# A change to a kernel

A Trainium2 kernel in raw Bass. Each change is traced through the code before it is run; then its result is given, and at the end why.

## The inputs

From the reference program:

~~~python
D_MODEL = 2048
BATCH = 1
SEQ = 256
DEPTH = 1
DEC_BATCH = 8
DEC_SEQ = 16
PAST_LEN = 256
CHUNK = 64
D_POOL = D_MODEL // 4
POOL_WINDOWS = (2, 4, 8, 16)
N_POOL_GROUPS = len(POOL_WINDOWS)
POOL_GROUP = D_POOL // N_POOL_GROUPS
POOL_HIST = max(POOL_WINDOWS) - 1
D_ATTN = D_MODEL - D_POOL
HEAD_DIM = 64
V_DIM = 2 * HEAD_DIM
N_HEADS = D_ATTN // V_DIM
ROT_DIM = HEAD_DIM // 4
ROPE_THETA = 500000.0
Q_BLOCK = 128
D_IN = D_POOL + 3 * D_ATTN
PEER_HEADS = 8
N_KEYS = 128
N_EXPERTS = N_KEYS * N_KEYS
D_KEY = 256
D_HALF = D_KEY // 2
PEER_TOPK = 16
PEER_BLOCK = 128
EPS = 1e-6
kernel_name = "hybrid_pool_diffattn_peer_stream_step"
_drawn_inputs = setup_inputs
def setup_inputs(seed: int = 0) -> dict:
    key = jax.random.key(seed)
    ks = jax.random.split(key, 24)
    f32 = jnp.float32
    nrm = lambda k, shp: jax.random.normal(k, shp, f32)
    return {
        "x_prompt": nrm(ks[0], (BATCH, SEQ, D_MODEL)),
        "x_sample": nrm(ks[1], (DEC_BATCH, DEC_SEQ, D_MODEL)),
        "cache_k": nrm(ks[2], (DEPTH, DEC_BATCH, PAST_LEN, N_HEADS, 2, HEAD_DIM)),
        "cache_v": nrm(ks[3], (DEPTH, DEC_BATCH, PAST_LEN, N_HEADS, V_DIM)),
        "state_pool": nrm(ks[4], (DEPTH, DEC_BATCH, POOL_HIST, D_POOL)),
        "norm1_g": 1.0 + 0.02 * nrm(ks[5], (DEPTH, D_MODEL)),
        "w_in": nrm(ks[6], (DEPTH, D_MODEL, D_IN)) * D_MODEL ** -0.5,
        "w_pool": nrm(ks[7], (DEPTH, N_POOL_GROUPS, POOL_GROUP, POOL_GROUP)) * POOL_GROUP ** -0.5,
        "pool_scale": 1.0 + 0.02 * nrm(ks[8], (DEPTH, D_POOL)),
        "q_norm_g": 1.0 + 0.02 * nrm(ks[9], (DEPTH, HEAD_DIM)),
        "k_norm_g": 1.0 + 0.02 * nrm(ks[10], (DEPTH, HEAD_DIM)),
        "lambda_q1": 0.1 * nrm(ks[11], (DEPTH, HEAD_DIM)),
        "lambda_k1": 0.1 * nrm(ks[12], (DEPTH, HEAD_DIM)),
        "lambda_q2": 0.1 * nrm(ks[13], (DEPTH, HEAD_DIM)),
        "lambda_k2": 0.1 * nrm(ks[14], (DEPTH, HEAD_DIM)),
        "subln_g": 1.0 + 0.02 * nrm(ks[15], (DEPTH, V_DIM)),
        "w_out": nrm(ks[16], (DEPTH, D_MODEL, D_MODEL)) * D_MODEL ** -0.5,
        "norm2_g": 1.0 + 0.02 * nrm(ks[17], (DEPTH, D_MODEL)),
        "w_pq": nrm(ks[18], (DEPTH, D_MODEL, PEER_HEADS * D_KEY)) * D_MODEL ** -0.5,
        "sub_keys": nrm(ks[19], (DEPTH, 2, N_KEYS, D_HALF)) * D_HALF ** -0.5,
        "u_tab": nrm(ks[20], (DEPTH, N_EXPERTS, D_MODEL)) * D_MODEL ** -0.5,
        "v_tab": nrm(ks[21], (DEPTH, N_EXPERTS, D_MODEL)) * PEER_HEADS ** -0.5,
    }
def setup_inputs(seed=0):
    import zlib
    import numpy as np
    out = dict(_drawn_inputs(seed))
    spreads = {}
    factors = {'pool_scale': 50.08, 'q_norm_g': 2.983, 'subln_g': 36.058, 'norm2_g': 19.117}
    for name, (base, spread) in spreads.items():
        noise = np.random.default_rng([zlib.crc32(name.encode()), seed]).standard_normal(out[name].shape)
        drawn = base * np.exp(spread * noise) if base else spread * noise
        out[name] = __import__('jax').numpy.asarray(drawn.astype(out[name].dtype))
    for name, factor in factors.items():
        out[name] = (out[name] * factor).astype(out[name].dtype)
    return out
~~~

## The kernel

This version passes the check below. Parts that the changes do not touch are left out, as marked.

~~~python
import math
from contextlib import ExitStack
import numpy as np
import concourse.bass as bass
from concourse import mybir
P = 128
D = 2048
KC = D // P
SEQ, DEC_B, DEC_S, PAST = 256, 8, 16, 256
NT = (SEQ + DEC_B * DEC_S) // P
T = NT * P
DPOOL, DATT, HEADS, HD, VD = 512, 1536, 12, 64, 128
# ... lines 13 to 16 left out
PH, TOPK, NKEY = 8, 16, 128
# ... lines 18 to 21 left out
W = 512
# ... lines 23 to 25 left out
N_WIN, N_WOUT, N_WPQ = 40, 16, 16
BASE_POOL = 36
BASE_WOUT = N_WIN
BASE_WPQ = BASE_WOUT + N_WOUT
BASE_U = BASE_WPQ + N_WPQ
BASE_V = BASE_U
N_SWEEPS, N_PARTS = 5, 13
SWEEPS_AT = {6: (0, 1), 7: (2, 3), 8: (4,), 10: (5, 6), 11: (7, 8), 12: (9,), 14: (10, 11), 15: (12, 13)}
# ... lines 34 to 40 left out
TU = SEQ
DOTS = PH * TOPK
LAST_DOT = 124
NUB = 3
UR = 4
# ... lines 46 to 57 left out
VS = 4
# ... lines 59 to 89 left out
def hybrid_layer(nc, I, O):
    F32, F32R, U32 = mybir.dt.float32, mybir.dt.float32r, mybir.dt.uint32
    ALU, ACT, AX = mybir.AluOpType, mybir.ActivationFunctionType, mybir.AxisListType
    ds = bass.ds
    ctx = ExitStack()
    with ctx:
# ... lines 96 to 99 left out
        def at(name, kb, shape, dt=F32):
            return nc.alloc_sbuf_tensor_at(name, shape, dt, offset=base + int(kb * KB))
        xTh = at("xT_hi", 0, [P, KC, T], F32R)
        xTl = at("xT_lo", 24, [P, KC, T], F32R)
        ringH = at("ring_hi", 48, [P, 2, D], F32R)
        ringL = at("ring_lo", 64, [P, 2, D], F32R)
        raw = at("raw", 80, [P, 2, D])
# ... lines 107 to 109 left out
        MX, WK = 101.5, 149.5
# ... lines 111 to 162 left out
        hist = at("pool_hist", WK + 42, [P, W])
        wpl = at("w_pool", WK + 44, [P, 4, P])
        hh = at("h", WK, [P, NT, D])
        scores = at("scores", MX, [P, NT, D])
# ... lines 167 to 171 left out
        rootB = at("roots", WK + 56.5, [P, SEQ])
# ... lines 173 to 180 left out
        bi = at("best_index", WK + 40, [P, PH, 16], U32)
        bhl = at("best_hl", WK + 40.5, [P, 2, PH, 16], U32)
        bhf = at("best_hl_f", WK + 55.5, [P, 2, PH, 16])
# ... lines 184 to 190 stand in the diff
        adot = at("a_dots", MX + 47.5, [P, DOTS])
        zero = at("zeros", WK + 56.5, [P, TD])
        gt = at("g_tile", MX, [P, 2, 2, TD])
        at_ = at("a_tile", MX + 4, [P, 2, 2, TD])
# ... lines 195 to 204 stand in the diff
        pS = [psum[:, 1:3, 0:P], psum[:, 1:3, P:3 * P]]
        Gd = nc.dram_tensor("g_dense", (P, P, TD), F32, kind="Internal").ap()
        Ad = nc.dram_tensor("a_dense", (P, P, TU), F32, kind="Internal").ap()
# ... lines 208 to 215 left out
        hi_done, lo_done, split_used = sem("hi_done"), sem("lo_done"), sem("split_used")
        n_sq, n_rt, n_ready, tr_ready, tr_hi, tr_free = (sem(x) for x in "n_sq n_rt n_ready tr_ready tr_hi tr_free".split())
        gain_turn, gain_ev = sem("gain_turned"), sem("gain_ready")
        dg_ready, root_bc, root_ev, u_scaled = (sem(x) for x in "dg_ready root_bc root_ev u_scaled".split())
# ... lines 220 to 224 left out
        p_tr, p_qkT, p_S, p_mx, p_exp, p_W, p_WT, p_WTe, p_o, p_oe = (sem("p_" + x) for x in "tr qkT S mx exp W WT WTe o oe".split())
# ... lines 226 to 232 left out
        key_in, key_tr, key_ev, qT_rdy, qT_ev, sc_rdy, sc_ev = (sem(x) for x in "key_in key_tr key_ev qT_rdy qT_ev sc_rdy sc_ev".split())
        best_rdy, best_exp, rt_ready = (sem(x) for x in "best_rdy best_exp rt_ready".split())
        g_zero, g_scat = sem("g_zeroed"), sem("g_scattered")
        u_in = [sem(f"u_in{i}") for i in range(UR)]
        u_turn, u_hi_done, u_lo_done, u_used, gelu_done = (sem(x) for x in "u_turn u_hi u_lo u_used gelu_done".split())
        a_store = [sem("a_store0"), sem("a_store1")]
        ag_in = [sem("ag_in0"), sem("ag_in1")]
        v_in = [sem(f"v_in{i}") for i in range(VS)]
# ... lines 241 to 243 left out
        dot_done, dot_gelu = sem("dot_done"), sem("dot_gelu")
        w_mult, wh_done, wl_done, z_done, acc_done, y_done = (sem(x) for x in "w_mult wh_done wl_done z_done acc_done y_done".split())
        y_out = sem("y_out")
# ... lines 247 to 253 stand in the diff
                eng.wait_ge(proj_ready, blk * 2 + (t + 1))
            else:
                eng.wait_ge(split_used, n_last + 3)
# ... lines 257 to 259 left out
        def _(sp):
            def load(n, slot, parts, free):
                sp.wait_ge(free[0], free[1])
                for dst, src in parts:
                    sp.dma_start(dst, src).then_inc(raw_ready[slot], 16)
            def weight_step(n, slot, w, kq, cols):
                load(n, slot, [(raw[:, slot, k * W:(k + 1) * W], w[(kq * KQ + k) * P:(kq * KQ + k + 1) * P, cols])
                               for k in range(KQ)], (lo_done, n + 1))
            with sp.Fori(0, NG) as g:
                for s in range(12):
                    if s == 1:
                        sp.wait_ge(x_in[NT - 1], 16)
                    blk, kq = divmod(s, 4)
                    weight_step(g * 12 + s, s % 2, I["w_in"][0], kq, ds(g * GW + DPOOL + blk * DATT, W))
            for kq in range(4):
                weight_step(BASE_POOL + kq, kq % 2, I["w_in"][0], kq, ds(0, W))
            for nb in range(4):
                for i, kq in enumerate(W_OUT_ORDER):
                    weight_step(nb * 4 + (BASE_WOUT + i), i % 2, I["w_out"][0], kq, slice(nb * W, (nb + 1) * W))
            with sp.Fori(0, 4) as nb:
# ... lines 280 to 306 stand in the diff
                sp.dma_start(gt[:, par, :, :], Gd[ds(j * 2, 2), :, :].rearrange("q p t -> p q t")).then_inc(ag_in[par], 16)
                sp.dma_start(at_[:, par, :, :], Ad[ds(j * 2, 2), :, 0:TD].rearrange("q p t -> p q t")).then_inc(ag_in[par], 16)
# ... lines 309 to 326 stand in the diff
                for par in range(2):
                    sp.wait_ge(w_mult, it * 2 + (par - 1))
                    v_routes(it * 2 + par, par)
                    for q in range(2):
                        s = 2 * par + q
                        sp.wait_ge(lo_done, it * VS + (s + BASE_V - 1))
                        v_weights(it * VS + s, s)
            sp.wait_ge(row_used, SLOTS)
            sp.dma_start(y_rows[NT - 1], hh[:, NT - 1, :]).then_inc(y_out, 16)
            for t in range(NT - 1):
                for half in range(2):
                    sp.wait_ge(y_done, 4 * t + 2 * half + 2)
                    cols = slice(half * 2 * W, (half + 1) * 2 * W)
                    sp.dma_start(y_rows[t][:, cols], hh[:, t, cols]).then_inc(y_out, 16)
            sp.wait_ge(y_out, 16 * (1 + 2 * (NT - 1)))
            sp.wait_ge(kv_stored, NG * 96)
            sp.wait_ge(pool_out, 16 * 9)
        @block.gpsimd
        def _(pool):
            xp = [I["x_prompt"][0, 0:P, :], I["x_prompt"][0, P:2 * P, :], I["x_sample"].rearrange("b s d -> (b s) d")]
            for t in range(NT):
                pool.dma_start(xin[:, t, :], xp[t]).then_inc(x_in[t], 16)
            for m, nme in enumerate(("q_norm_g", "k_norm_g")):
                pool.dma_start(gqk[:, m, :], I[nme].broadcast_to([P, HD])).then_inc(small_in, 16)
            pool.dma_start(pscale, I["pool_scale"][0].rearrange("(g c) -> c g", c=P)).then_inc(small_in, 16)
            pool.dma_start(subg, I["subln_g"].rearrange("o c -> c o")).then_inc(small_in, 16)
            for m, nme in enumerate(("lambda_q1", "lambda_k1", "lambda_q2", "lambda_k2")):
                pool.dma_start(lin[:, m * HD:(m + 1) * HD], I[nme].broadcast_to([P, HD])).then_inc(small_in, 16)
            def loop_wait(sem, value, signal=pool_passed):
                pool.wait_ge(sem, value)
                pool.sem_inc(signal, 1)
            pool.wait_ge(tr_free, KC)
            pool.wait_ge(n_sq, NT)
            with pool.Fori(0, NG) as g:
                def k_load(b):
                    loop_wait(s_kt, g * 8 + (b + 1))
                    kv = I["cache_k"][0, b].rearrange("(c p) h m e -> p c (h m e)", p=P)
                    pool.dma_start(kc[:, b % 2, :, :], kv[:, :, ds(g * GW, GW)]).then_inc(kc_in[b % 2], 16)
                k_load(0)
                for b in range(DEC_B):
# ... lines 367 to 371 left out
                    pool.dma_start(vc[:, j, :, :], vv[:, :, ds(g * GW, GW)]).then_inc(vc_in[j], 16)
                    if b == 1:
# ... lines 374 to 379 left out
                        for t in range(2):
                            pool.dma_start(kp[t * P:(t + 1) * P, ds(g * GW, GW)], qk[:, 1, t, :]).then_inc(kv_stored, 16)
                            pool.dma_start(vp[t * P:(t + 1) * P, ds(g * GW, GW)], vs[:, t, :]).then_inc(kv_stored, 16)
                        pool.dma_start(ks[:, ds(g * GW, GW)], qk[:, 1, 2, :]).then_inc(kv_stored, 16)
                        pool.dma_start(vv[:, ds(g * GW, GW)], vs[:, 2, :]).then_inc(kv_stored, 16)
# ... lines 385 to 394 left out
            def gather_dot(i):
                if i >= NUB:
                    pool.wait_ge(dot_done, i - NUB + 1)
# ... lines 398 to 427 left out
            while gathered < DOTS:
                gather_dot(gathered)
                gathered += 1
            rows = I["v_tab"][0]
            def gather_row(k):
                if k >= NVB:
                    pool.wait_ge(row_used, k - NVB + 1)
                pool.indirect_dma_start(
                    out=vrow[k % NVB][:, :], out_offset=None, in_=rows,
                    in_offset=bass.IndirectOffsetOnAxis(ap=routeU[:, NT - 1, 1, k:k + 1], axis=0)).then_inc(row_in[k % NVB], 16)
            pool.wait_ge(dot_done, DOTS)
            gather_row(0)
            pool.wait_ge(u_used, P)
            for k in range(1, SLOTS):
                gather_row(k)
        @block.scalar
        def _(act):
# ... lines 445 to 451 stand in the diff
            act.dma_start(grow[KC:2 * KC, :], I["norm2_g"].rearrange("o (k c) -> (o k) c", c=P)).then_inc(g_in1, 16)
            def split_hi(n, slot, src=None):
                if src is None:
                    act.wait_ge(raw_ready[slot], n * 32 + (64 - 32 * (slot % 2)))
                act.wait_ge(split_used, n + 1)
                A(ringH[:, slot, :], raw[:, slot, :], ACT.Copy).then_inc(hi_done, 1)
            def x_hi(p, k):
                act.wait_ge(tr_ready, p * KC + k + 1)
                A(xTh[:, k, :], bank[4 + k % 4][:, 0:T], ACT.Copy, scale=gT[:, p * KC + k:p * KC + k + 1]).then_inc(tr_hi, 1)
            def square(p, t, src):
                A(junk[:, :], src[:, t, :], ACT.Square, accum_out=ssx[:, t:t + 1]).then_inc(n_sq, 1)
                act.wait_ge(n_sq, p * NT + t + 1)
            def roots():
                A(rtx, ssx, ACT.Sqrt, scale=1.0 / D, bias=epsv).then_inc(n_rt, 1)
# ... lines 466 to 468 left out
            A(gT, bank[3][:, 0:2 * KC], ACT.Copy).then_inc(gain_ev, 1)
# ... lines 470 to 481 left out
            A(lame, lamin[:, 0:2], ACT.Exp).then_inc(lam_b, 1)
            with act.Fori(0, NG) as g:
                def evac_block(blk, tiles=range(NT)):
                    dst = qk[:, blk, :, :] if blk < 2 else vs[:, :, :]
                    for t in tiles:
                        wait_block(act, t, g * 3 + blk, g * 12 + (4 * blk + 3))
                        act.wait_ge(n_ready, 1)
                        A(dst[:, t, :], bank[t][:, :], ACT.Copy, scale=rrx[:, t:t + 1]).then_inc(proj_free, 1)
                for s in range(SPLIT, 12):
                    split_hi(g * 12 + s, s % 2)
                    m = s // 4 - 1
                    if s in (4, 8):
                        evac_block(m)
                        act.wait_ge(proj_free, g * 9 + (3 + 3 * m + 3))
                        A(sq[:, m * 3 * GW:(m + 1) * 3 * GW], qk[:, m, :, :].rearrange("p b c -> p (b c)"), ACT.Square).then_inc(q_sq, 1)
                    if s in (5, 9):
                        act.wait_ge(q_ss, g * 2 + (m + 1))
                        A(rt48[:, 24 * m:24 * m + 24], ss48[:, 24 * m:24 * m + 24], ACT.Sqrt, scale=1.0 / HD, bias=epsv).then_inc(q_rt, 1)
                def p_evac(h):
                    act.wait_ge(p_tr, g * 4 + (h + 1))
                    A(qkT[:, h % 2, :], bank[0][:, :], ACT.Copy).then_inc(p_qkT, 1)
# ... lines 503 to 510 left out
                def p_wev(m):
                    nkt = m % 2 + 1
                    act.wait_ge(p_WT, g * 8 + (m + 2))
                    A(WTp[:, 0:nkt, :].rearrange("p a b -> p (a b)"), bank[3][:, 0:nkt * P], ACT.Copy).then_inc(p_WTe, 1)
                def p_oev(m):
                    act.wait_ge(p_o, g * 8 + (m + 1))
                    A(oall[:, m, :], bank[3][:, 0:P], ACT.Copy).then_inc(p_oe, 1)
# ... lines 518 to 526 left out
                A(qTs[:, :, :].rearrange("p h t -> p (h t)"), bank[6][:, :], ACT.Copy).then_inc(sTe, 1)
                A(kTn[:, :, :].rearrange("p h t -> p (h t)"), bank[7][:, :], ACT.Copy).then_inc(sTe, 1)
# ... lines 529 to 532 left out
                for b in range(DEC_B):
# ... lines 534 to 543 left out
                    A(wTs[:, :, :].rearrange("p a b -> p (a b)"), bank[7][:, 0:384], ACT.Copy).then_inc(s_we, 1)
# ... lines 545 to 553 left out
                    A(oall[:, 8 + b, :], bank[7][:, 0:P], ACT.Copy).then_inc(s_oe, 1)
                act.wait_ge(s_oe, g * 8 + 9)
                act.wait_ge(p_oe, g * 8 + 9)
                A(sq[:, 0:D], oall[:, :, :].rearrange("p a b -> p (a b)"), ACT.Square).then_inc(o_sq, 1)
                act.wait_ge(o_ss, g + 1)
                A(ro16, so16, ACT.Sqrt, scale=1.0 / VD, bias=epsv).then_inc(o_rt, 1)
                split_hi(g * 12 + 15, 1)
                for i in range(4):
                    act.wait_ge(o_t, g * 4 + (i + 1))
                    if i < 2:
                        A(mixTh[:, ds(g * 4 + (4 + 2 * i), 2), 0:SEQ], bank[3 + i][:, :].rearrange("p (h t) -> p h t", h=2),
                          ACT.Copy, scale=subg).then_inc(o_hi, 1)
# ... lines 566 to 576 left out
            act.dma_start(hist[0:DEC_B * HIST, :], I["state_pool"][0].rearrange("b j c -> (b j) c")).then_inc(pl_in, 16)
            act.dma_start(wpl[:, :, :], I["w_pool"][0].rearrange("g c d -> c g d")).then_inc(pl_in, 16)
            for t in range(NT):
                wait_block(act, t, 9, BASE_POOL + 3)
                A(ptok[:, t, :], bank[t][:, :], ACT.Copy, scale=rrx[:, t:t + 1]).then_inc(proj_free, 1)
            for t in range(NT):
                act.dma_start(hh[:, t, :], xp[t]).then_inc(h_in, 16)
            act.dma_start(gbc[:, :], I["norm2_g"].broadcast_to([P, D])).then_inc(g_in2, 16)
            split_hi(BASE_WOUT + 1, 1)
            act.wait_ge(pl_zero, 1)
            for gg in range(4):
                act.wait_ge(pl_tr, gg + 1)
                A(ub[:, gg, 16:272], bank[3 + gg][:, 0:256], ACT.Copy)
                A(ub[:, gg, 272:528].rearrange("p (b s) -> p b s", b=8)[:, :, 16:32],
                  bank[3 + gg][:, 256:384].rearrange("p (b s) -> p b s", b=8), ACT.Copy).then_inc(pl_up, 1)
# ... lines 592 to 598 left out
            for gg in range(4):
                act.wait_ge(pl_mm, gg + 1)
                A(mixTh[:, gg, :], bank[3 + gg][:, 0:T], ACT.Copy, scale=pscale[:, gg:gg + 1]).then_inc(pl_hi, 1)
# ... lines 602 to 607 left out
            def score_evac(nb):
                for t in range(NT):
                    act.wait_ge(sc_rdy, nb * 3 + t + 1)
                    act.wait_ge(n_ready, 2)
                    A(scores[:, t, nb * W:(nb + 1) * W], bank[4 + t][:, :], ACT.Copy, scale=rrx[:, t:t + 1]).then_inc(sc_ev, 1)
            def q_evac(nb):
                for sub in range(4):
                    if sub < 3:
                        act.wait_ge(qT_rdy, nb * 3 + sub + 1)
# ... lines 617 to 622 stand in the diff
                    act.dma_start(keyr[:, :, :], I["sub_keys"][0].rearrange("c k d -> k c d")).then_inc(key_in, 16)
                    for t in range(NT):
                        act.wait_ge(h_done, 10 + t)
                        square(1, t, hh)
                    roots()
                    for k in range(12, KC):
                        x_hi(1, k)
                if s == 3:
                    act.wait_ge(key_tr, 1)
                    A(keyT[:, :, :].rearrange("p c k -> p (c k)"), bank[7][:, 0:256], ACT.Copy).then_inc(key_ev, 1)
                if s == 4:
                    act.wait_ge(root_bc, 1)
                    act.wait_ge(g_zero, 16 * (P // 8))
                    A(rootB[:, :], bank[7][:, 256:512], ACT.Copy).then_inc(root_ev, 1)
                if s % 4 == 0 and s:
                    q_evac(s // 4 - 1)
                if s % 4 == 1 and s > 1:
                    score_evac(s // 4 - 1)
                for quarter, part in QUARTER_IN_PQ.get(s - 1, ()):
# ... lines 642 to 685 stand in the diff
            with act.Fori(1, P // VS) as it:
                for s in range(VS):
                    act.wait_ge(split_used, it * VS + (s + BASE_V - 1))
                    v_hi(it * VS + s, s, it)
                    if s % 2 == 0:
                        act.wait_ge(split_used, it * VS + (s + BASE_V))
                        w_hi(it * 2 + s // 2, s // 2)
        @block.vector
        def _(dve):
# ... lines 695 to 697 left out
            def refined_rsqrt(r, root, total, tmp, n):
# ... lines 699 to 705 left out
                V.tensor_scalar(tmp, tmp, -0.5, 1.5, ALU.mult, ALU.add)
                drain()
                V.tensor_tensor(r, r, tmp, ALU.mult)
# ... lines 709 to 715 stand in the diff
                V.tensor_tensor(ringL[:, slot, :], raw[:, slot, :], ringH[:, slot, :].bitcast(F32), ALU.subtract).then_inc(lo_done, 1)
            def x_lo(p, k):
                dve.wait_ge(tr_hi, p * KC + k + 1)
                V.scalar_tensor_tensor(out=xTl[:, k, :], in0=bank[4 + k % 4][:, 0:T], scalar=gT[:, p * KC + k:p * KC + k + 1],
                                       in1=xTh[:, k, :].bitcast(F32), op0=ALU.mult, op1=ALU.subtract).then_inc(tr_free, 1)
            def row_roots(p):
                dve.wait_ge(n_rt, p + 1)
                refined_rsqrt(rrx, rtx, ssx, nwt[:, 0:NT], D)
# ... lines 724 to 747 left out
            with dve.Fori(0, NG) as g:
# ... lines 749 to 787 left out
                def p_comb(m):
# ... lines 789 to 798 left out
                    V.scalar_tensor_tensor(out=Wp[:, 0:nk], in0=pP[:, qt, 0, 0:nk], scalar=pst[:, qt, 6:7], in1=Wp[:, 0:nk],
                                           op0=ALU.mult, op1=ALU.subtract).then_inc(p_W, 1)
# ... lines 801 to 834 left out
                V.tensor_reduce(so16, sq[:, 0:D].rearrange("p (a e) -> p a e", e=VD), AX.X, ALU.add).then_inc(o_ss, 1)
# ... lines 836 to 884 left out
            for gg in range(4):
                dve.wait_ge(pl_hi, gg + 1)
                V.scalar_tensor_tensor(out=mixTl[:, gg, :], in0=bank[3 + gg][:, 0:T], scalar=pscale[:, gg:gg + 1],
                                       in1=mixTh[:, gg, :].bitcast(F32), op0=ALU.mult, op1=ALU.subtract).then_inc(pl_lo, 1)
# ... lines 889 to 901 left out
            def sweep(n):
                nb, step = divmod(n, N_SWEEPS)
                dve.wait_ge(sc_ev, 3 * nb + 3)
# ... lines 905 to 926 left out
            def routing_part(t, j):
# ... lines 928 to 942 left out
                elif j == 6:
# ... lines 944 to 947 left out
                    V.tensor_tensor(bv[:, :, :], bv[:, :, :], bst[:, 0, :].unsqueeze(2).broadcast_to([P, PH, TOPK]), ALU.subtract).then_inc(best_rdy, 1)
# ... lines 949 to 971 left out
            def routing_quarter(nb, j):
# ... lines 973 to 990 left out
                elif j == 2:
# ... lines 992 to 995 left out
                    V.tensor_tensor(bv[:, heads, :], bv[:, heads, :], bst[:, 0, heads].unsqueeze(2).broadcast_to([P, 2, TOPK]),
                                    ALU.subtract).then_inc(best_rdy, 1)
# ... lines 998 to 1006 left out
                else:
# ... lines 1008 to 1017 left out
                    V.scalar_tensor_tensor(out=place, in0=i2, scalar=float(P), in1=i1, op0=ALU.mult, op1=ALU.add)
                    drain()
# ... lines 1020 to 1025 stand in the diff
                    add_residual(3)
                    V.memset(ones[:, :], 1.0)
                if s == 1:
                    for k in range(12, KC):
                        x_lo(1, k)
                    row_roots(1)
                    for t in range(2):
                        last = V.tensor_scalar(diag[:, t, :], ident, rrx[:, t:t + 1], None, ALU.mult)
                    last.then_inc(dg_ready, 1)
                if s == 2:
                    dve.wait_ge(g_in2, 16)
# ... lines 1037 to 1061 stand in the diff
                V.tensor_tensor_reduce(row[:, :], row[:, :], xrow[:, :], 1.0, 0.0, ALU.mult, ALU.add, adot[:, i:i + 1]).then_inc(dot_done, 1)
# ... lines 1063 to 1069 stand in the diff
                    routing_quarter(quarter, part)
                if tile_part(m):
                    routing_part(*tile_part(m))
# ... lines 1073 to 1080 stand in the diff
            def w_lo(j):
                dve.wait_ge(wh_done, j + 1)
                V.tensor_tensor(wtl[:, j % 2, :, :], wt[:, j % 2, :, :], wth[:, j % 2, :, :].bitcast(F32), ALU.subtract).then_inc(wl_done, 1)
            def add_row(k):
                if k == 0:
                    dve.wait_ge(dot_gelu, 1)
                    V.tensor_tensor(wval[:, :], adot[:, :], route[:, NT - 1, 0, :], ALU.mult)
                    drain()
                dve.wait_ge(row_in[k % NVB], 16 * (k // NVB + 1))
                if k:
                    dve.wait_ge(row_used, k)
# ... lines 1092 to 1103 stand in the diff
                    else:
                        w_lo(m // 2 + 1)
                while added < min(SLOTS, SLOTS * (m + 1 - LAG) // (P - LAG - 2)):
                    add_row(added)
                    added += 1
            for t in range(NT - 1):
                for c in range(4):
                    dve.wait_ge(acc_done, 4 * t + c + 1)
                    ysl = hh[:, t, c * W:(c + 1) * W]
                    V.tensor_tensor(ysl, bank[4 * t + c][:, :], ysl, ALU.add).then_inc(y_done, 1)
        @block.tensor
        def _(pe):
            MM, TR = nc.tensor.matmul, nc.tensor.transpose
            for one in (p_WT, s_S, s_w):
                pe.sem_inc(one, 1)
            pe.sem_inc(split_used, 2)
            pe.sem_inc(s_o, 2)
            pe.sem_inc(s_kt, 2)
# ... lines 1122 to 1125 left out
            def next_turn(p, k):
                pe.wait_ge(tr_free, p * KC + k - 3)
# ... lines 1128 to 1130 left out
            def three(out, h1, l1, h2, l2, first, last):
                MM(out, h1, h2, start=first, stop=False)
                MM(out, h1, l2, start=False, stop=False)
                return MM(out, l1, h2, start=False, stop=last)
            def weight_tile(n, slot, kq, t, xh, xl, free, order=(0, 1, 2, 3), turned=None):
                if t == 0:
                    pe.wait_ge(lo_done, n + 3)
# ... lines 1138 to 1147 left out
                if t == NT - 1:
                    last.then_inc(split_used, 1)
# ... lines 1150 to 1155 left out
            TR(bank[3][:, 0:2 * KC], grow[0:2 * KC, :], cst[0:2 * KC, C_ID:C_ID + 2 * KC]).then_inc(gain_turn, 1)
# ... lines 1157 to 1162 left out
            pe.sem_inc(proj_free, 3)
# ... lines 1164 to 1168 left out
            pe.wait_ge(tr_free, KC)
# ... lines 1170 to 1310 left out
            def key_scores(nb):
                pe.wait_ge(qT_ev, nb * 4 + 4)
                pe.wait_ge(key_ev, 1)
                if nb:
                    pe.wait_ge(sc_ev, nb * 3)
# ... lines 1316 to 1320 left out
            for nb in range(4):
                for kq in range(4):
                    n = BASE_WPQ + nb * 4 + kq
                    pe.wait_ge(lo_done, n + 3)
                    if nb == 0:
                        pe.wait_ge(tr_free, KC + KQ * kq + KQ)
                    subs = (3, 0, 1, 2) if nb == 0 and kq == 0 else (0, 1, 2, 3)
                    for sub in subs:
# ... lines 1329 to 1332 left out
                        for k in range(KQ):
                            c = slice(k * W + sub * P, k * W + (sub + 1) * P)
                            last = three(bank[sub][:, 0:T], ringH[:, kq % 2, c], ringL[:, kq % 2, c],
                                         xTh[:, kq * KQ + k, :], xTl[:, kq * KQ + k, :], kq == 0 and k == 0, kq == 3 and k == KQ - 1)
                        if sub == subs[3]:
                            last.then_inc(split_used, 1)
                        elif kq == 3:
                            last.then_inc(qT_rdy, 1)
                    if nb == 0 and kq == 0:
                        for k in range(12, KC):
                            next_turn(1, k)
                    if nb == 0 and kq == 1:
                        pe.wait_ge(key_in, 16)
                        pe.wait_ge(tr_free, 2 * KC)
                        for c in range(2):
                            last = TR(bank[7][:, c * P:(c + 1) * P], keyr[:, c, :], ident)
# ... lines 1349 to 1352 left out
                        for t in range(2):
                            last = MM(bank[7][:, 256 + t * P:256 + (t + 1) * P], ones[:, :], diag[:, t, :], start=True, stop=True)
                        last.then_inc(root_bc, 1)
# ... lines 1356 to 1391 stand in the diff
                    for c in range(4):
                        cs = slice(c * W, (c + 1) * W)
                        ts = slice(t * P, (t + 1) * P)
                        last = three(bank[4 * t + c][:, :], wth[:, par, q, ts], wtl[:, par, q, ts],
                                     vH[s][:, cs], vL[s][:, cs], begin, end)
                        if end:
# ... lines 1398 to 1404 stand in the diff
            with pe.Fori(0, P // VS - 1) as it:
                for u in range(2):
                    pe.wait_ge(wl_done, it * 2 + (u + 2))
                    for q in range(2):
                        v_step(it * VS + (2 * u + 2 + q), 1 - u, q, (2 * u + 2 + q) % VS)
# ... lines 1410 to 1412 left out
INS = ["x_prompt", "x_sample", "cache_k", "cache_v", "state_pool", "norm1_g", "w_in", "w_pool", "pool_scale", "q_norm_g",
       "k_norm_g", "lambda_q1", "lambda_k1", "lambda_q2", "lambda_k2", "subln_g", "w_out", "norm2_g", "w_pq", "sub_keys",
       "u_tab", "v_tab"]
OUTS = [("y_prompt", (1, SEQ, D)), ("y_sample", (DEC_B, DEC_S, D)), ("k_prompt", (1, 1, SEQ, HEADS, 2, HD)),
# ... lines 1417 to 1419 left out
def kernel(**inputs):
    import numpy as _np
    import concourse.bacc as _bacc
    from concourse import mybir as _mybir
    from concourse.bass_utils import run_bass_kernel_spmd as _run
    nc = _bacc.Bacc("TRN2", target_bir_lowering=False, num_devices=1)
# ... lines 1426 to 1431 stand in the diff
        outs[name] = nc.dram_tensor("out_" + name, shape, _mybir.dt.float32, kind="ExternalOutput").ap()
    hybrid_layer(nc, ins, outs)
    r = _run(nc, [arrays], core_ids=[0])
    return tuple(r.results[0]["out_" + name] for name, _ in OUTS)
~~~

## The check

Each version is built for the chip and then run in the instruction-level simulator with its race detector on. The run must end, and the outputs must be finite and agree with the reference within bounds. A version can fail by a data race, a semaphore race, a deadlock, NaN or inf, wrong values, a read of memory that it has not written, or a refusal by the build. The simulator fills memory that was never written with NaN and refuses most reads of bytes that still belong to an earlier tile.

## Change 1, to the kernel above

~~~diff
--- before.py
+++ after.py
@@ -184,7 +184,9 @@
         route = at("route", MX + 43, [P, NT, 3, PH * TOPK])
         routeU = at("route_place", MX + 43, [P, NT, 3, PH * TOPK], U32)
         bst = prm[:, 424:440].rearrange("p (a h) -> p a h", a=2)
-        rawu = [raw[:, 0, :], raw[:, 1, :], at("raw2", MX + 24, [P, D])[:, :], at("raw3", MX + 32, [P, D])[:, :]]
+        rawu = [at("u_raw0", MX + 24, [P, D])[:, :], at("u_raw1", MX + 32, [P, D])[:, :], raw[:, 0, :], raw[:, 1, :]]
+        uH = [ringH[:, 0, :], ringL[:, 0, :], ringH[:, 1, :], ringL[:, 1, :]]
+        uL = [at(f"u_lo{i}", kb, [P, D], F32R)[:, :] for i, kb in enumerate((MX + 24, MX + 32, 80, 88))]
         aout = at("gelu_out", MX + 40, [P, 2, TU])
         urow = [at(f"u_row{i}", MX + 8 * i, [P, D]) for i in range(NUB)]
         xrow = at("x_rows", WK + 24, [P, D])
@@ -195,10 +197,11 @@
         wt = at("w_tile", MX + 8, [P, 2, 2, TD])
         wth = at("w_hi", MX + 12, [P, 2, 2, TD], F32R)
         wtl = at("w_lo", MX + 16, [P, 2, 2, TD], F32R)
-        vraw = [at("v_raw0", WK + 32, [P, D])[:, :], at("v_raw1", WK + 40, [P, D])[:, :], raw[:, 0, :], raw[:, 1, :]]
+        vraw = [at("v_raw0", WK + 32, [P, D])[:, :], at("v_raw1", WK + 40, [P, D])[:, :],
+                at("v_raw2", MX + 24, [P, D])[:, :], at("v_raw3", MX + 32, [P, D])[:, :]]
         vH = [ringH[:, 0, :], ringH[:, 1, :], at("v_hi2", 0, [P, D], F32R)[:, :], at("v_hi3", 8, [P, D], F32R)[:, :]]
         vL = [ringL[:, 0, :], ringL[:, 1, :], at("v_lo2", 16, [P, D], F32R)[:, :], at("v_lo3", 24, [P, D], F32R)[:, :]]
-        vrow = [at(f"v_row{i}", kb, [P, D]) for i, kb in enumerate((WK + 24, 32, 40, MX + 24, MX + 32))]
+        vrow = [at(f"v_row{i}", kb, [P, D]) for i, kb in enumerate((WK + 24, 32, 40, 80, 88))]
         wval = at("w_values", WK + 48.5, [P, SLOTS])
         psum = ctx.enter_context(nc.psum_tensor("banks", [P, 8, 512], F32))
         bank = [psum[:, i, :] for i in range(8)]
@@ -247,7 +250,6 @@
         pool_passed = sem("pool_passed")
         ident = cst[:, C_ID:C_ID + P]
         iota = cst[:, C_IOTA:C_IOTA + P]
-        u_v = I["u_tab"][0].rearrange("(p q) d -> p q d", q=P)
         v_v = I["v_tab"][0].rearrange("(p q) d -> p q d", q=P)
         def wait_block(eng, t, blk, n_last):
             if t < NT - 1:
@@ -280,27 +282,17 @@
                 for kq in range(4):
                     weight_step(nb * 4 + (BASE_WPQ + kq), kq % 2, I["w_pq"][0], kq, ds(nb * W, W))
             def u_load(m, slot):
-                sp.dma_start(rawu[slot], u_v[:, ds(m, 1), :].rearrange("p o d -> p (o d)")).then_inc(u_in[slot], 16)
-            def u_next(m, slot):
-                sp.wait_ge(u_turn, m * 2 + (2 - 2 * UR))
-                u_load(m, slot)
-            def store_gelu(m, k):
-                sp.wait_ge(gelu_done, m + 3)
-                sp.dma_start(Ad[ds(m, 1), :, :].rearrange("o p x -> (o p) x"), aout[:, k, :]).then_inc(a_store[k], 16)
+                sp.dma_start(rawu[slot], I["u_turned"][ds(m, 1), :, :].rearrange("o p d -> p (o d)")).then_inc(u_in[slot], 16)
             sp.wait_ge(split_used, BASE_WPQ + 2)
-            u_load(2, 2)
-            u_load(3, 3)
+            u_load(0, 0)
+            u_load(1, 1)
             for m in range(2):
                 sp.wait_ge(lo_done, BASE_U + m + 1)
-                u_load(m, m)
-            for m in range(UR, 2 * UR):
-                u_next(m, m % UR)
-                if m >= 6:
-                    store_gelu(m - 6, m % 2)
-            with sp.Fori(2, P // UR) as it:
+                u_load(2 + m, 2 + m)
+            with sp.Fori(1, P // UR) as it:
                 for q in range(UR):
-                    u_next(it * UR + q, q)
-                    store_gelu(it * UR + (q - 6), q % 2)
+                    sp.wait_ge(u_used, it * UR + (q + 1 - UR))
+                    u_load(it * UR + q, q)
             def v_weights(m, slot):
                 sp.dma_start(vraw[slot], v_v[:, ds(m, 1), :].rearrange("p o d -> p (o d)")).then_inc(v_in[slot], 16)
             def v_routes(j, par):
@@ -309,18 +301,16 @@
             sp.wait_ge(rt_ready, ROUTED)
             v_weights(0, 0)
             v_weights(1, 1)
-            for m in range(P - 6, P - 2):
-                store_gelu(m, m % 2)
+            for k in range(2):
+                sp.wait_ge(a_store[k], 16 * 2)
             sp.wait_ge(dot_done, DOTS)
             sp.wait_ge(g_scat, 16 * N_SCATTER)
             v_routes(0, 0)
-            sp.wait_ge(u_turn, 2 * (P - 4) + 2)
+            sp.wait_ge(u_used, P - 3)
             v_weights(2, 2)
-            sp.wait_ge(u_turn, 2 * (P - 3) + 2)
+            sp.wait_ge(u_used, P - 2)
             v_weights(3, 3)
             v_routes(1, 1)
-            store_gelu(P - 2, 0)
-            store_gelu(P - 1, 1)
             sp.wait_ge(a_store[0], 16 * 64)
             sp.wait_ge(a_store[1], 16 * 64)
             with sp.Fori(1, P // VS) as it:
@@ -445,7 +435,6 @@
             A = nc.scalar.activation
             for one in (p_oe, s_kTe, s_exp, s_we, s_oe):
                 act.sem_inc(one, 1)
-            act.sem_inc(gelu_done, 2)
             xp = [I["x_prompt"][0, 0:P, :], I["x_prompt"][0, P:2 * P, :], I["x_sample"].rearrange("b s d -> (b s) d")]
             act.dma_start(cst[:, :], I["cst"]).then_inc(S_const, 16)
             act.dma_start(grow[0:KC, :], I["norm1_g"].rearrange("o (k c) -> (o k) c", c=P)).then_inc(g_in1, 16)
@@ -617,6 +606,13 @@
                     else:
                         act.wait_ge(split_used, BASE_WPQ + nb * 4 + 3 + 3)
                     A(qTk[:, sub, :], bank[sub][:, 0:T], ACT.Copy).then_inc(qT_ev, 1)
+            def u_hi(m):
+                act.wait_ge(u_in[m % UR], 16 * (m // UR) + 16)
+                if m >= UR:
+                    act.wait_ge(u_used, m - UR + 1)
+                else:
+                    act.wait_ge(split_used, BASE_U + 1 + m // 2)
+                A(uH[m % UR], rawu[m % UR], ACT.Copy).then_inc(u_hi_done, 1)
             for s in range(16):
                 split_hi(BASE_WPQ + s, s % 2)
                 if s == 1:
@@ -642,44 +638,45 @@
                     if part == 2:
                         act.wait_ge(best_rdy, quarter + 1)
                         A(bv[:, 2 * quarter:2 * quarter + 2, :], bv[:, 2 * quarter:2 * quarter + 2, :], ACT.Exp).then_inc(best_exp, 1)
+            for m in range(2):
+                u_hi(m)
             def best_weights(n, heads):
                 act.wait_ge(best_rdy, n + 1)
                 A(bv[:, heads, :], bv[:, heads, :], ACT.Exp).then_inc(best_exp, 1)
-            def u_hi(m, k):
-                for g in range(2):
-                    act.wait_ge(u_turn, 2 * m + g + 1)
-                    if m >= 2:
-                        act.wait_ge(u_used, m - 1)
-                    A(ringH[:, k, g * 2 * W:(g + 1) * 2 * W], psum[:, 2 + 2 * g:4 + 2 * g, :], ACT.Copy).then_inc(u_hi_done, 1)
             def gelu(m, k):
-                act.wait_ge(u_scaled, m + 3)
+                act.wait_ge(u_scaled, m + (UR + 1))
                 A(aout[:, k, :], aout[:, k, :], ACT.Gelu_apprx_tanh).then_inc(gelu_done, 1)
+                act.wait_ge(gelu_done, m + 1)
+                act.dma_start(Ad[m], aout[:, k, :]).then_inc(a_store[k], 16)
             q_evac(3)
             score_evac(3)
-            u_hi(0, 0)
-            for m in range(P):
-                if m + 1 < P:
-                    u_hi(m + 1, (m + 1) % 2)
-                else:
-                    act.wait_ge(dot_done, DOTS)
-                    A(adot[:, :], adot[:, :], ACT.Gelu_apprx_tanh).then_inc(dot_gelu, 1)
+            for m in range(1, P):
+                if m >= 2:
+                    u_hi(m)
                 for quarter, part in QUARTER_IN_U.get(m - 1, ()):
                     if part == 2:
                         best_weights(quarter, slice(2 * quarter, 2 * quarter + 2))
                 if tile_part(m - 1) and tile_part(m - 1)[1] == 6:
                     best_weights(QUARTERS + (NT - 1 - tile_part(m - 1)[0]), slice(0, PH))
-                if m:
-                    gelu(m - 1, (m - 1) % 2)
-            gelu(P - 1, 1)
+                if m >= UR:
+                    gelu(m - UR, m % 2)
             def v_hi(m, s, sets):
                 act.wait_ge(v_in[s], sets * 16 + 16)
                 A(vH[s], vraw[s], ACT.Copy).then_inc(hi_done, 1)
             def w_hi(j, par):
                 act.wait_ge(w_mult, j + 1)
                 A(wth[:, par, :, :], wt[:, par, :, :], ACT.Copy).then_inc(wh_done, 1)
+            act.wait_ge(u_used, P - 3)
             v_hi(0, 0, 0)
+            gelu(P - 4, 0)
+            act.wait_ge(dot_done, DOTS)
+            A(adot[:, :], adot[:, :], ACT.Gelu_apprx_tanh).then_inc(dot_gelu, 1)
+            gelu(P - 3, 1)
+            gelu(P - 2, 0)
+            act.wait_ge(u_used, P - 1)
+            v_hi(1, 1, 0)
             w_hi(0, 0)
-            v_hi(1, 1, 0)
+            gelu(P - 1, 1)
             v_hi(2, 2, 0)
             w_hi(1, 1)
             v_hi(3, 3, 0)
@@ -709,7 +706,7 @@
                 drain()
             dve.sem_inc(o_lo, 1)
             dve.sem_inc(lo_done, 2)
-            dve.sem_inc(u_scaled, 2)
+            dve.sem_inc(u_scaled, UR)
             V.memset(epsv, EPS).then_inc(z_done, 1)
             def split_lo(n, slot):
                 dve.wait_ge(hi_done, n + 1)
@@ -1020,6 +1017,9 @@
                     V.tensor_scalar(routeU[:, 0:1, 2, places].rearrange("p o x -> p (o x)"), place, cst[:, C_AD + NT:C_AD + NT + 1],
                                     cst[:, C_AD:C_AD + 1], ALU.mult, ALU.add).then_inc(rt_ready, 1)
                 drain()
+            def u_lo(m):
+                dve.wait_ge(u_hi_done, m + 1)
+                V.tensor_tensor(uL[m % UR], rawu[m % UR], uH[m % UR].bitcast(F32), ALU.subtract).then_inc(u_lo_done, 1)
             for s in range(16):
                 split_lo(BASE_WPQ + s, s % 2)
                 if s == 0:
@@ -1037,25 +1037,19 @@
                     V.scalar_tensor_tensor(out=xrow[:, :], in0=hh[:, NT - 1, :], scalar=rrx[:, NT - 1:NT], in1=gbc[:, :],
                                            op0=ALU.mult, op1=ALU.mult)
                     drain()
-                for n in SWEEPS_AT.get(s, ()):
+                for i, n in enumerate(SWEEPS_AT.get(s, ())):
                     sweep(n)
+                    if s == 15:
+                        u_lo(i)
                 for quarter, part in QUARTER_IN_PQ.get(s, ()):
                     routing_quarter(quarter, part)
-            def scaled(m, k):
+            def scaled(m):
                 dve.wait_ge(u_used, m + 1)
                 if m >= 2:
-                    dve.wait_ge(a_store[k], 16 * (m // 2))
+                    dve.wait_ge(a_store[m % 2], 16 * (m // 2))
                 if m == 0:
                     dve.wait_ge(root_ev, 1)
-                V.tensor_tensor(aout[:, k, :], bank[k][:, 0:TU], rootB[:, :], ALU.mult).then_inc(u_scaled, 1)
-            def u_lo(m, k):
-                for g in range(2):
-                    if g == 1 and m >= 2:
-                        scaled(m - 2, k)
-                    cols = slice(g * 2 * W, (g + 1) * 2 * W)
-                    dve.wait_ge(u_hi_done, 2 * m + g + 1)
-                    V.tensor_tensor(ringL[:, k, cols], psum[:, 2 + 2 * g:4 + 2 * g, :].rearrange("p b x -> p (b x)"),
-                                    ringH[:, k, cols].bitcast(F32), ALU.subtract).then_inc(u_lo_done, 1)
+                V.tensor_tensor(aout[:, m % 2, :], bank[m % UR][:, 0:TU], rootB[:, :], ALU.mult).then_inc(u_scaled, 1)
             def dot(i):
                 dve.wait_ge(urow_in[i % NUB], 16 * (i // NUB + 1))
                 row = urow[i % NUB]
@@ -1063,7 +1057,8 @@
             sweep(3 * N_SWEEPS - 1)
             dots = 0
             for m in range(P):
-                u_lo(m, m % 2)
+                if m >= 2:
+                    u_lo(m)
                 if m < N_SWEEPS:
                     sweep(3 * N_SWEEPS + m)
                 for quarter, part in QUARTER_IN_U.get(m, ()):
@@ -1073,8 +1068,8 @@
                 while dots < dots_after(m):
                     dot(dots)
                     dots += 1
-            scaled(P - 2, 0)
-            scaled(P - 1, 1)
+                if m >= UR - 1:
+                    scaled(m - (UR - 1))
             def w_product(j):
                 dve.wait_ge(ag_in[j % 2], 32 * (j // 2 + 1))
                 V.tensor_tensor(wt[:, j % 2, :, :], at_[:, j % 2, :, :], gt[:, j % 2, :, :], ALU.mult).then_inc(w_mult, 1)
@@ -1092,12 +1087,19 @@
                 acc = hh[:, NT - 1, :]
                 V.scalar_tensor_tensor(out=acc, in0=vrow[k % NVB][:, :], scalar=wval[:, k:k + 1], in1=acc,
                                        op0=ALU.mult, op1=ALU.add).then_inc(row_used, 1)
+            def v_lo(m):
+                dve.wait_ge(hi_done, BASE_V + m + 1)
+                V.tensor_tensor(vL[m % VS], vraw[m % VS], vH[m % VS].bitcast(F32), ALU.subtract).then_inc(lo_done, 1)
+            scaled(P - 3)
+            v_lo(0)
+            scaled(P - 2)
             w_product(0)
+            scaled(P - 1)
             w_lo(0)
             added = 0
             for m in range(P):
-                dve.wait_ge(hi_done, BASE_V + m + 1)
-                V.tensor_tensor(vL[m % VS], vraw[m % VS], vH[m % VS].bitcast(F32), ALU.subtract).then_inc(lo_done, 1)
+                if m:
+                    v_lo(m)
                 if m + 2 < P:
                     if m % 2 == 0:
                         w_product(m // 2 + 1)
@@ -1356,36 +1358,16 @@
                     if kq == 0 and nb:
                         key_scores(nb - 1)
             key_scores(3)
-            def u_turns(n, it, slot, g):
-                pe.wait_ge(u_in[slot], it * 16 + 16)
-                pe.wait_ge(u_lo_done, n * 2 + (g - 1))
-                for i in range(8):
-                    b = 8 * g + i
-                    last = TR(bank[2 + b // 4][:, b % 4 * P:(b % 4 + 1) * P], rawu[slot][:, b * P:(b + 1) * P], ident)
-                last.then_inc(u_turn, 1)
-            def u_step(m, it, q, turns=True):
+            def u_step(m, q):
                 pe.wait_ge(u_scaled, m + 1)
+                pe.wait_ge(u_lo_done, m + 1)
                 for b in range(KC):
-                    if turns and b in (2, 8):
-                        u_turns(m + 1, it + (q + 1) // UR, (q + 1) % UR, b // 8)
-                    if b % 8 == 0:
-                        pe.wait_ge(u_lo_done, m * 2 + (b // 8 + 1))
                     c = slice(b * P, (b + 1) * P)
-                    k = q % 2
-                    last = three(bank[k][:, 0:TU], ringH[:, k, c], ringL[:, k, c], xTh[:, b, 0:TU], xTl[:, b, 0:TU], b == 0, b == KC - 1)
+                    last = three(bank[q][:, 0:TU], uH[q][:, c], uL[q][:, c], xTh[:, b, 0:TU], xTl[:, b, 0:TU], b == 0, b == KC - 1)
                 last.then_inc(u_used, 1)
-            pe.wait_ge(sc_ev, 4 * NT)
-            pe.wait_ge(u_in[0], 16)
-            for g in range(2):
-                for i in range(8):
-                    b = 8 * g + i
-                    last = TR(bank[2 + b // 4][:, b % 4 * P:(b % 4 + 1) * P], rawu[0][:, b * P:(b + 1) * P], ident)
-                last.then_inc(u_turn, 1)
-            with pe.Fori(0, P // UR - 1) as it:
+            with pe.Fori(0, P // UR) as it:
                 for q in range(UR):
-                    u_step(it * UR + q, it, q)
-            for q in range(UR):
-                u_step(P - UR + q, P // UR - 1, q, q + 1 < UR)
+                    u_step(it * UR + q, q)
             def v_step(m, par, q, s, begin=False, end=False):
                 pe.wait_ge(lo_done, m + (BASE_V + 3))
                 for t in range(TD // P):
@@ -1398,7 +1380,7 @@
                             last.then_inc(acc_done, 1)
                 if not end:
                     last.then_inc(split_used, 1)
-            pe.wait_ge(gelu_done, P + 2)
+            pe.wait_ge(u_scaled, P + UR)
             pe.wait_ge(wl_done, 1)
             v_step(0, 0, 0, 0, begin=True)
             v_step(1, 0, 1, 1)
@@ -1426,6 +1408,8 @@
     arrays, ins, outs = {"in_cst": constants()}, {}, {}
     for name in INS:
         arrays["in_" + name] = _np.ascontiguousarray(inputs[name])
+    rows = arrays["in_u_tab"][0].reshape(P, P, KC, P)
+    arrays["in_u_turned"] = _np.ascontiguousarray(rows.transpose(1, 3, 2, 0)).reshape(P, P, D)
     for name, a in arrays.items():
         ins[name[3:]] = nc.dram_tensor(name, a.shape, _mybir.dt.from_np(a.dtype), kind="ExternalInput").ap()
     for name, shape in OUTS:
~~~

### Trace

1. Hunks, in order.
- Buffers: `rawu` becomes MX+24, MX+32, raw0, raw1. New `uH` is ringH0, ringL0, ringH1, ringL1, and `uL` lies on the same bytes as `rawu`.
- `vraw[2:4]` moves to MX+24 and MX+32; `vrow[3:5]` moves to 80 and 88.
- `u_v` goes.
- SP: loads from `I["u_turned"]`, paced by `u_used`; the gelu stores leave SP.
- ACT: the `gelu_done` pre-increment goes; `u_hi` reads SBUF; `gelu` issues its own store; the tail is reordered.
- DVE: `u_scaled` starts at UR; `u_lo(0)` and `u_lo(1)` sit at s = 15; `scaled` lags by 3; there is a new `v_lo`.
- PE: transposes go; `u_step` uses banks 0 to 3.
- Host: builds `in_u_turned`.

2. Host layout. `rows` is (p, q, k, c), and `transpose(1, 3, 2, 0)` gives [q][c, k*128+p] = u[p*128+q, k*128+c]. The removed transpose of `rawu[:, b*P:(b+1)*P]` also gave [c, p] in block b. `uH[q][:, c]` is therefore the same stationary operand. The name `in_u_turned` enters `arrays` before the loop with `name[3:]`, so `I["u_turned"]` exists and holds data.

3. The load is `I["u_turned"][ds(m, 1), :, :].rearrange("o p d -> p (o d)")`. The slice is (1, 128, 2048), so the string yields [128, 2048], and `rawu[slot]` is [128, 2048]. Both name 262144 elements; the source runs c-major then d, and the destination runs partition then column. In flat order each byte lands where `u_step` expects it. The destination's partition step is still its dim 0, as the Trainium skill's SBUF page requires.

4. Addresses. MX = 101.5, so u_raw0 is 125.5 to 133.5 and u_raw1 is 133.5 to 141.5, ending where `aout` begins (MX+40). `scores` and the three `urow` end at MX+24. The old raw2 and raw3 held these bytes from the same wait, `split_used` at BASE_WPQ+2. No new region is entered.

5. First use of slots 2 and 3. SP waits `lo_done` >= BASE_U+m+1. With the pre-increment of 2, m = 0 means split_lo of step BASE_U-2 (raw slot 0) and m = 1 the step in slot 1. Each split_lo follows its split_hi, so raw0 and raw1 are free.

6. First use of the rings. `u_hi(0)` and `u_hi(1)` wait `split_used` >= BASE_U+1; with the pre-increment of 2, PE has finished step 14, which read ringH0 and ringL0. `u_hi(2)` and `u_hi(3)` wait BASE_U+2, which is step 15 and slot 1. Closed.

7. In-place subtract. `V.tensor_tensor(uL[m % UR], rawu[m % UR], uH[m % UR].bitcast(F32), ALU.subtract)` writes exactly the addresses it reads. ACT's read of `rawu` is ordered by `u_hi_done` >= m+1. Exact overlap of equal patterns moves no element, and `tensor_tensor` has no 2-port mode in the Trainium skill's VectorE page, so no second half runs ahead. All operands start at partition 0.

8. Steady loop. For m = 8: SP waits `u_used` >= 5, so step 4 is done and slot 0 is free. `u_hi(8)` waits `u_in[0]` >= 48 (the third load) and `u_used` >= 5. PE waits `u_scaled` >= 9, which is 4 plus scaled(0) to scaled(4), so bank 0 is drained, and `u_lo_done` >= 9. The last trip, m = 127, needs `u_used` >= 124 and `u_scaled` >= 128, which is scaled(123). All counts agree.

9. Banks at the seam. PE drops the wait on `sc_ev` 12. `u_step` touches only banks 0 to 3, and `key_scores(3)` already waits `qT_ev` >= 16, so q_evac(3) has read them. Scores sit in banks 4 to 6. They are reused only by `v_step`, after `u_scaled` >= P+UR; DVE's `sweep(15)` waited `sc_ev` >= 12 before that, and scaled(0) waited `root_ev` for bank 7. Closed by order through DVE.

10. Deadlock at s = 15. DVE runs split_lo(15), sweep(12), then u_lo(0), which needs u_hi(0). ACT issues that after its loop, and score_evac(2), which sweep(12) needs, ran at s = 13. u_hi(0) needs only step 14 of PE and load 0. Nothing there waits on DVE past split_lo(15).

11. Loop cross-waits. ACT at trip m does u_hi(m), the best weights for m-1, then gelu(m-4), whose scaled(m-4) DVE issued at trip m-1. DVE at trip m does u_lo(m), its routing, then scaled(m-3), which needs store m-5; ACT issued that at trip m-1. Each wait points backwards. Starting ACT at m = 1 drops only index -1, which the DVE loop never visits.

12. Stores. `gelu` waits `gelu_done` >= m+1 on its own engine before the DMA, so the data is complete. `scaled(m)` waits `a_store[m % 2]` >= 16*(m//2): for m = 6 that is 48, stores 0, 2 and 4. One store per semaphore is in flight, so no mixed count can meet a wait. Both finish at 16*64. SP's early wait for 32 on each covers stores 0 to 3, which are the rows v_routes(0) and v_routes(1) read.

13. Tail rings. v_hi(0) writes ringH0 (uH[0], last read by step 124) after `u_used` >= 125. v_lo(0) writes ringL0, which is uH[1] of step 125; scaled(P-3) ahead of it waits `u_used` >= 126. v_hi(1) writes ringH1 (step 126) after 127. v_lo(1) writes ringL1 (step 127) after scaled(P-1), which waits 128. v_hi(2) overwrites xTh after gelu(P-1), hence after step 127. Each is exact.

14. Tail buffers and progress. v_weights(2) and v_weights(3) wait for `u_used` 125 and 126, freeing MX+24 and MX+32. vrow 3 and 4 at 80 and 88 are gathered after `pool.wait_ge(u_used, P)`.
- scaled(126) needs store 124, which ACT issues straight after v_hi(0).
- w_product(0) needs v_routes(0), which needs only early stores, the dots and the scatter.
- scaled(127) needs store 125, issued before gelu(126).
- w_hi(0) follows w_product(0), and gelu(127) follows scaled(127).
No cycle appears.

15. Weighing. The riskiest new access is v_lo(0) over ringL0 while uH[1] could still be read; the `u_used` wait in `scaled(P - 3)` closes it. Synchronisation, banks and values all close. The load of step 3 carries the right bytes in the right order. The forecast is a pass.

Verdict before the run: it passes the check (chance of passing: 66 in 100).

### Result

The version passed the check. It also gave the right result on a Trainium2 chip.

## Why change 1 passed

A near version deadlocked:

~~~text
DeadlockException: Deadlock detected!
simulate(): machine quiescent with 7 timeline(s) still parked — deadlock:
  Core 0: DVE waits for ACT, ACT waits for DVE.
  The program has branches, so an instruction said to be still to come may never run.
  Core 0: DVE is stuck at I-5608 (TensorReduce, kernel.py:1005): best_exp (Sem187) is 1 and must be >= 2. ACT I-3582 (Activation, kernel.py:645) would add 1, but comes 13 instructions after I-3561, where ACT is stuck; 3 more instructions would add to it.
[cut]
~~~

From that version to this one:

~~~diff
--- before.py
+++ after.py
@@ -651,6 +651,7 @@
             q_evac(3)
             score_evac(3)
-            for m in range(2, P):
-                u_hi(m)
+            for m in range(1, P):
+                if m >= 2:
+                    u_hi(m)
                 for quarter, part in QUARTER_IN_U.get(m - 1, ()):
                     if part == 2:
~~~

The easiest place to break was ACT's loop start. `u_hi(0)` and `u_hi(1)` now run ahead of the loop, so starting it at 2 looks natural. The loop also serves the routing, one trip late: ACT trip m handles `QUARTER_IN_U.get(m - 1, ())`, while DVE's `for m in range(P):` handles `QUARTER_IN_U.get(m, ())`. Index 0 of DVE belongs to ACT's trip 1.

The passing version writes `for m in range(1, P):` with `if m >= 2:` around `u_hi(m)`, so trip 1 skips only the split and keeps the exponentials.

The near version began at 2, so index 0 was never served. Its message fits: DVE sits at I-5608, a TensorReduce, with `best_exp` at 1 and 2 needed. ACT's next increment, I-3582, is an Activation that comes 13 instructions after I-3561, where ACT itself waits for DVE. The contents of `QUARTER_IN_U` are left out, but in trip 1 `u_hi` is guarded off and `gelu` needs `m >= UR`, so the repair can add only exponentials of index 0; the one that DVE awaited was among them. What I-3561 waits on is not printed either.

The rule comes from the code and is confirmed by the message: an exponential that DVE awaits must be issued on ACT before any ACT wait that depends on DVE passing that point.

The trace in hindsight. Step 11 decided it: "Starting ACT at m = 1 drops only index -1, which the DVE loop never visits" is exactly the point where the near version broke. It closed this in one clause, and the last step named another access, `v_lo(0)` over ringL0, as riskiest. Step 11 did not need the left-out `QUARTER_IN_U`, since index -1 lies outside DVE's `range(P)`. Step 3 found the load's bytes in the right order; the pass gave right values, and the chip run gave the right result too.

To carry over. When a loop's start moves because some of its work was hoisted ahead of it, check every other body that the skipped trips carried, especially those serving index m - 1 of a loop on another engine.
